# Hybrid block: indexed attention, state-space branch, gates, feed-forward

A Trainium2 kernel in Tile, and a series of changes to it. Each change is traced through the code, then its result is given.

The kernel keeps 256 tokens as two row blocks and multiplies them by streamed weights, splitting each fp32 operand into a high and a low part and adding three products in PSUM. `feed` loads weight tiles of up to 2048 columns into `wraw`, copies their high parts on Activation and their low parts on the Vector engine, and hands them to `mixed`, which uses seven products per pair of K-tiles in some quads and plain products elsewhere. Side jobs (attention, state-space steps, operand sums) are generators advanced by `tick`, whose rules hold back all but their `FREES` steps during seven-product chunks. The tensor and Activation engines follow the code's order between `manual_schedule` and `manual.close()`; Tile orders everything else by data and by the slots of each tag. Gates, the attention branch, the output projection and the feed-forward part follow.

## The inputs

The reference program's inputs, by name, type and shape:

~~~text
x: float32 [1, 256, 2048]
w_in: float32 [1, 2048, 14480]
w_gate: float32 [1, 2048, 4096]
w_attn_branch: float32 [1, 2048, 2048]
w_ssm_branch: float32 [1, 4096, 2048]
w_out: float32 [1, 2048, 2048]
conv_w: float32 [1, 4, 6144]
conv_b: float32 [1, 6144]
dt_bias: float32 [1, 64]
a_log: float32 [1, 64]
d_skip: float32 [1, 64]
g_ssm_norm: float32 [1, 4096]
g_mix: float32 [1, 2048]
g_ffn: float32 [1, 2048]
w_ffn_in: float32 [1, 2048, 11264]
w_ffn_out: float32 [1, 5632, 2048]
g_final: float32 [2048]
~~~

## The kernel

This version passes the check below. Parts that the changes do not touch are left out, as marked.

~~~python
import math
from contextlib import ExitStack, nullcontext
import concourse.bass as bass
import concourse.tile as tile
from concourse import mybir
from concourse._compat import with_exitstack
F32 = mybir.dt.float32
F32R = mybir.dt.float32r
AF = mybir.ActivationFunctionType
ALU = mybir.AluOpType
AX = mybir.AxisListType
P = 128
S = 256
T = S // P
D = 2048
KT = D // P
HD = 128
NH = 16
NKV = 4
NIDX = 16
IDX = 64
TOPK = 64
W_SSM = 4096
GROUPS = 8
SH = 64
HPG = SH // GROUPS
DFF = 5632
NPAIR = DFF // 512
EPS = 1e-6
NEG_VIS = -3.0e38
NEG_SEL = -3.4028e38
NEG_BIAS = -1.0e30
PAIR_GROUPS = ((0, 4, (1, 1, 1, 0)), (4, 8, (1, 1, 1, 0)), (8, 11, None))
QUADS = (1, 1, 1, 0)
MIXES = (
    ((0, 0, 0, 0), ()),
    ((1, 1, 0, 0), ((2, 0), (2, 1), (0, 0), (1, 0), (0, 1), (1, 1), (3, 0), (3, 1))),
    ((1, 1, 1, 0), ((3, 0), (3, 1), (0, 0), (1, 0), (2, 0), (0, 1), (1, 1), (2, 1))),
    ((1, 1, 1, 0), ((3, 0), (3, 1), (0, 1), (0, 0), (1, 0), (2, 0), (1, 1), (2, 1))),
)
START = 4
THREE = (10,)
FOUR = (16,)
NHL = 5
AHEAD = 60
PLAIN = 2
def mix_of(block):
    return MIXES[0 if block < PLAIN else 2 if block in THREE else 3 if block in FOUR else 1]
BANK, FREES, LATER = range(3)
C_GM = 0
C_CW = 16
C_CB = 208
C_GF = 256
C_GS = 272
C_DS = 304
C_N = 336
K_ID = 0
K_TRI = 128
K_T = 256
K_CA = 256
K_SA = 384
K_CI = 512
K_SI = 576
K_V0 = 640
K_V1 = 768
K_N = 1024
@with_exitstack
def hybrid_block(ctx, tc, xt, x, consts, cols, heads, gfin, w_a, w_i, w_m, w_g, w_ab, w_sb, w_o, w_f1, w_f2, out):
    nc = tc.nc
    cp = ctx.enter_context(tc.tile_pool(name="cp", bufs=1))
    wraw = ctx.enter_context(tc.tile_pool(name="wraw", bufs=3))
    whi = ctx.enter_context(tc.tile_pool(name="whi", bufs=NHL))
    wlo = ctx.enter_context(tc.tile_pool(name="wlo", bufs=NHL))
    big = ctx.enter_context(tc.tile_pool(name="big", bufs=11))
    mid = ctx.enter_context(tc.tile_pool(name="mid", bufs=8))
    ev = ctx.enter_context(tc.tile_pool(name="ev", bufs=4))
    sm = ctx.enter_context(tc.tile_pool(name="sm", bufs=2))
    smx_ctx = ctx.enter_context(ExitStack())
    smx = smx_ctx.enter_context(tc.tile_pool(name="smx", bufs=2))
    dp = ctx.enter_context(tc.tile_pool(name="dp", bufs=1, space=bass.MemoryType.DRAM))
    uop = smx_ctx.enter_context(tc.tile_pool(name="uop", bufs=1))
    pctx = ctx.enter_context(ExitStack())
    mm = pctx.enter_context(tc.tile_pool(name="mm", bufs=4, space=bass.MemoryType.PSUM))
    trp = pctx.enter_context(tc.tile_pool(name="trp", bufs=4, space=bass.MemoryType.PSUM))
    uid = [0]
    def nm(s):
        uid[0] += 1
        return f"{s}_{uid[0]}"
    def big_t(shape, dt=F32, name="b"):
        return big.tile(shape, dt, tag="s8", name=nm(name))
    def mid_t(shape, dt=F32, name="m"):
        return mid.tile(shape, dt, tag="s4", name=nm(name))
    def ev_t(shape, name):
        return ev.tile(shape, F32, tag="ev", name=nm(name))
    def tr_t(shape, name="tr"):
        return trp.tile(shape, F32, tag="tr", name=nm(name))
    def sd_t(shape, name="sd"):
        return trp.tile(shape, F32, tag="tr", name=nm(name))
    PRE = 3000
    hi_ops = []
    xt_sb = [big_t([P, 8, S], name="xt") for _ in range(2)]
    def load_xt(k0, k1):
        i = k0 // 8
        nc.sync.dma_start(xt_sb[i][:, k0 % 8 : k0 % 8 + k1 - k0, :], xt[:, k0:k1, :])
    kc = cp.tile([P, K_T], F32, name="kc")
    tabs = mid_t([P, K_N - K_T], name="tabs")
    colp = cp.tile([P, C_N], F32, name="colp")
    headp = cp.tile([SH, 2], F32, name="headp")
    ident = kc[:, K_ID : K_ID + P]
    tri = kc[:, K_TRI : K_TRI + P]
    neg_half = cp.tile([P, T], F32, name="neg_half")
    nc.gpsimd.memset(neg_half, -0.5)
    nc.scalar.activation(cp.tile([P, T], F32, name="early"), neg_half, AF.Copy)
    def ccol(base, i):
        return colp[:, base + i : base + i + 1]
    def rstd_of(ssq, n, name, eng=nc.gpsimd):
        w = ssq.shape[1]
        v = sm.tile([P, w], F32, tag="rv", name=nm("rv"))
        eng.tensor_scalar(v, ssq, 1.0 / n, EPS, ALU.mult, ALU.add)
        r = sm.tile([P, w], F32, tag=name, name=nm(name))
        nc.gpsimd.tensor_tensor(r, v, neg_half[:, :w], ALU.pow)
        q = sm.tile([P, w], F32, tag="rq", name=nm("rq"))
# ... lines 123 to 131 left out
    def hl_tiles():
        return whi.tile([P, 1024], F32R, tag="hi", name=nm("hi")), wlo.tile([P, 1024], F32R, tag="lo", name=nm("lo"))
    def gemm(w, first, N, nk, lhs, before=None, late=0):
        ps = [mm.tile([P, 512], F32, tag="mm", name=nm("mm")) if before is None else tr_t([P, 512], "mm") for _ in range(T)]
        held = []
        def one(t, kt, rh, rl):
            lh, ll = lhs(kt, t)
            o = ps[t][:, :N]
            nc.tensor.matmul(o, lh, rh, start=(kt == 0), stop=False)
            nc.tensor.matmul(o, lh, rl, start=False, stop=False)
            nc.tensor.matmul(o, ll, rh, start=False, stop=(kt == nk - 1))
        kt = 0
        for c in range(nk // 4):
            if before is not None:
                before(c)
            with tc.high_priority(PRE):
                raw = wraw.tile([P, 4, 512], F32, tag="raw", name=nm("raw"))
                rawf = raw.rearrange("p k n -> p (k n)")
                if before is None or c > 0:
                    nc.sync.dma_start(rawf[:, : 4 * N], w[first + c])
                else:
                    for q in range(2):
                        first_load = nc.sync.dma_start(rawf[:, q * N : (q + 1) * N], w[first][:, q * N : (q + 1) * N])
            if before is not None and c == 0:
                with tc.issue_after(first_load.ins):
                    before(0, 1)
                    with tc.high_priority(PRE):
                        nc.sync.dma_start(rawf[:, 2 * N : 4 * N], w[first][:, 2 * N : 4 * N])
            for h in range(2):
                src = rawf[:, 2 * h * N : 2 * (h + 1) * N]
                with tc.high_priority(PRE):
                    if nk - late <= kt < nk - 8:
                        hi, lo = mid_t([P, 1024], F32R, name="hi"), mid_t([P, 1024], F32R, name="lo")
                    else:
                        hi, lo = hl_tiles()
                    step = N if before is not None and kt == 0 else 2 * N
                    for q in range(0, 2 * N, step):
                        o = slice(q, q + step)
                        hi_ops.append(nc.scalar.activation(hi[:, o], src[:, o], AF.Copy))
                        nc.vector.tensor_tensor(lo[:, o], src[:, o], hi[:, o].bitcast(F32), ALU.subtract)
                for k in range(2):
                    rh = hi[:, k * N : (k + 1) * N]
                    rl = lo[:, k * N : (k + 1) * N]
                    for t in range(T):
                        if t > 0 and kt >= nk - late:
                            held.append((t, kt, rh, rl))
                        else:
                            one(t, kt, rh, rl)
                    kt += 1
        for a in held:
            one(*a)
        return ps
    def split(dst_hi, dst_lo, src, g=None):
        if g is None:
            nc.scalar.activation(dst_hi, src, AF.Copy)
            nc.vector.tensor_tensor(dst_lo, src, dst_hi.bitcast(F32), ALU.subtract)
        else:
            nc.scalar.activation(dst_hi, src, AF.Copy, scale=g)
            nc.vector.scalar_tensor_tensor(dst_lo, src, g, dst_hi.bitcast(F32), ALU.mult, ALU.subtract)
    def trans_split(src, dst_hi, dst_lo, gbase=None):
        for h in range(2):
            tp = tr_t([P, 2, S])
            for c in range(2):
                for t in range(T):
                    o = (2 * h + c) * P
                    nc.tensor.transpose(tp[:, c, t * P : (t + 1) * P], src(t, o), ident)
            if gbase is None:
                split(dst_hi[:, 2 * h : 2 * h + 2, :], dst_lo[:, 2 * h : 2 * h + 2, :], tp)
            else:
                for c in range(2):
                    k = 2 * h + c
                    split(dst_hi[:, k, :], dst_lo[:, k, :], tp[:, c, :], colp[:, gbase + k : gbase + k + 1])
    ua = [big_t([P, 2, 8, P], F32R, name="ua") for _ in range(4)]
    def xt_of(k):
        return xt_sb[k // 8][:, k % 8, :]
# ... lines 207 to 219 left out
    def lhs_u(k, t):
        q, j = divmod(k, 4)
        return ua[q][:, 0, 2 * j + t, :], ua[q][:, 1, 2 * j + t, :]
    def lhs_of(hi, lo):
        def f(k, t):
            i, j = divmod(k, 8)
            return hi[i][:, j, t * P : (t + 1) * P], lo[i][:, j, t * P : (t + 1) * P]
        return f
    def lhs_quads(tiles):
        def f(k, t):
            a = tiles[k // 4]
            return a[:, 0, k % 4, t * P : (t + 1) * P], a[:, 1, k % 4, t * P : (t + 1) * P]
        return f
    wzf = smx.tile([P, 512], F32, tag="rtmp", name="wz")[:, :256]
# ... lines 234 to 244 left out
    onec = cp.tile([P, 1], F32, name="onec")
    nc.gpsimd.memset(onec, 1.0)
    rstd = cp.tile([P, T], F32, name="rstd")
    def rs(t):
        return rstd[:, t : t + 1]
    rope = smx.tile([P, 384], F32, tag="rope", bufs=1, name="rope")
    def rope_apply(dst, src, t, nh, half):
# ... lines 252 to 254 left out
        tmp = smx.tile([P, 512], F32, tag="rtmp", name=nm("rtmp"))
# ... lines 256 to 268 left out
    widx = smx.tile([P, T, NIDX], F32, tag="widx", bufs=1, name="widx")
    dcols = cp.tile([P, 4, SH], F32, name="dcols")
    acum_d = dp.tile([SH, 384], F32, name="acum_d")
    kbd_h = mid_t([P, 2, S], F32R, name="kbdh")
    kbd_l = mid_t([P, 2, S], F32R, name="kbdl")
    isc = [cp.tile([P, P * (t + 1)], F32, name=f"isc{t}") for t in range(T)]
    inits = [tabs[:, K_V0 - K_T : K_V0 - K_T + P], tabs[:, K_V1 - K_T : K_V1 - K_T + S]]
    seen = [False] * T
    def operand_sums(f):
        sub = lambda o, a, b: nc.vector.tensor_tensor(o, a, b, ALU.subtract)
        nc.vector.tensor_tensor(f[:, 4, :], f[:, 1, :], f[:, 3, :], ALU.add)
        sub(f[:, 5, :], f[:, 4, :], f[:, 0, :])
        sub(f[:, 6, :], f[:, 2, :], f[:, 5, :])
        sub(f[:, 7, :], f[:, 0, :], f[:, 1, :])
    us = uop.tile([P, 2, 2, 3, P], F32R, name="us")
    us = [us[:, 0], us[:, 1]]
    uf = []
    for q in range(2):
        f = big_t([P, 8, P], name="uf")
        uf.append(f)
        for k in range(2):
            o = f[:, 2 * k : 2 * k + 2, :].rearrange("p t n -> p (t n)")
            nc.scalar.activation(o, xt_of(4 * q + k), AF.Copy, scale=ccol(C_GM, 4 * q + k))
        operand_sums(f)
        split(us[q][:, 0], us[q][:, 1], f[:, 4:7, :])
    manual = ctx.enter_context(ExitStack())
    manual.enter_context(tc.manual_schedule(engines={mybir.EngineType.PE, mybir.EngineType.Activation}))
    clock, events, count = [0], [], [0]
    sevens, closing = [False], [False]
    def plan_step(job, n):
        n, kind = n if isinstance(n, tuple) else (n, BANK)
        count[0] += 1
        events.append((clock[0] + n, count[0], kind, job))
    def advance(job):
        try:
            plan_step(job, next(job["steps"]))
        except StopIteration:
            job["done"] = True
    def job_of(steps):
        job = {"steps": steps, "done": False}
        advance(job)
        return job
    def finish(job, till=lambda: False):
        while not job["done"] and not till():
            events[:] = [e for e in events if e[3] is not job]
            advance(job)
    def tick(n):
        clock[0] += n
        flush()
        pump()
        fired = False
        for e in sorted(events, key=lambda e: e[:2]):
            if e[0] > clock[0] or e not in events or e[2] != FREES and sevens[0] or e[2] == BANK and (fired or closing[0]):
                continue
            events.remove(e)
            fired = fired or e[2] == BANK
            advance(e[3])
    chunks = []
    def mixed_chunks(w, first, N, mix):
        return [(w, first + 2 * q + part, N, bool(mix[0][q] and part == 0)) for q, part in mix[1]]
    for i in range(2 + GROUPS + 1 + NKV):
        chunks += [(w_m, 8 * i + c, 512, False) for c in range(8)] if i < PLAIN else mixed_chunks(w_m, 8 * i, 512, mix_of(i))
        if i == 2:
            chunks += mixed_chunks(w_i, 0, 384, MIXES[1])
        if 3 <= i <= 2 + GROUPS:
            chunks += [(w_sb, 4 * (i - 3) + c, 512, False) for c in range(4)]
    for i in range(2):
        chunks += mixed_chunks(w_g, 8 * i, 512, mix_of(15 + i))
    ready = {}
    room = [NHL]
    lows = []
    newest = [None]
    def flush():
        for f in lows:
            f()
        lows.clear()
    def feed():
        raws = []
        def load(n):
            w, i, N, _ = chunks[n]
            raw = wraw.tile([P, 4, 512], F32, tag="raw", name=nm("raw")).rearrange("p k n -> p (k n)")
            with tc.high_priority(PRE):
                nc.sync.dma_start(raw[:, : 4 * N], w[i])
            raws.append(raw)
        load(0)
        load(1)
        for n, (w, i, N, seven) in enumerate(chunks):
            raw = raws.pop(0)
            b = ready[n] = {}
            def part(src, *keys):
                w = src.shape[1]
                hi, lo = (v[:, :w] for v in hl_tiles())
                nc.scalar.activation(hi, src, AF.Copy)
                flush()
                def low():
                    newest[0] = nc.vector.tensor_tensor(lo, src, hi.bitcast(F32), ALU.subtract).ins
                lows.append(low)
                u = w // len(keys)
                for j, k in enumerate(keys):
                    b[k] = hi[:, j * u : (j + 1) * u], lo[:, j * u : (j + 1) * u]
            def ask():
                while room[0] == 0:
                    yield
                room[0] -= 1
            tile_of = lambda j, m=1: raw[:, j * N : (j + m) * N]
            if seven:
                yield from ask()
                flush()
                ta, tb = (mid_t([P, 1024], name="ts")[:, : 2 * N] for _ in range(2))
                nc.vector.tensor_tensor(ta, tile_of(2, 2), tile_of(1, 2), ALU.subtract)
                part(tile_of(0, 2), 0, 1)
                if n + 2 < len(chunks):
                    load(n + 2)
                yield from ask()
                part(ta, 4, 5)
                nc.vector.tensor_tensor(tb[:, :N], tile_of(3), ta[:, :N], ALU.subtract)
                nc.vector.tensor_tensor(tb[:, N:], tile_of(0), tb[:, :N], ALU.subtract)
                yield from ask()
                part(tb, 6, 7)
                yield from ask()
# ... lines 389 to 396 left out
    def pump():
        next(feeder, None)
    at = [0]
    def operand(n, key):
        if key not in ready.get(n, ()):
            pump()
        flush()
        return ready[n][key]
    def give():
        room[0] += 1
        pump()
    def products(ps, left, alloc, a, uses):
        begun = set()
        for c, b in uses:
            if c not in ps:
                ps[c] = alloc(c)
                begun.add(c)
        for x, part in ((a[0], 0), (a[0], 1), (a[1], 0)):
            for c, b in uses:
                left[c] -= 1
                nc.tensor.matmul(ps[c], x, b[part], start=c in begun, stop=left[c] == 0)
                begun.discard(c)
    def plain_chunk(ps, left, alloc, a_of, n, cuts, edge, done=None, close=False):
        steps = [(k, t) for k in range(2) for t in range(T)]
        if edge:
            steps.sort(key=lambda u: u[1])
        for k, t in steps:
            hi, lo = operand(n, k)
            products(ps, left, alloc, a_of(k, t), [((t, i), (hi[:, o : o + m], lo[:, o : o + m])) for i, (o, m) in enumerate(cuts)])
            if t == T - 1:
                give()
            if done is not None and k == 1:
                done(t)
            closing[0] = close and (k, t) >= (0, 1)
            tick(6)
        closing[0] = False
    def bank(n):
        return lambda c: mm.tile([P, 512], F32, tag="mm", name=nm("mm"))[:, :n]
    def plain(nk, N, lhs, done):
        ps = {}
        left = {(t, i): 3 * nk for t in range(T) for i in range(2)}
        for c in range(nk // 2):
            n = at[0]
            at[0] += 1
            first, last = c == 0, c == nk // 2 - 1
            plain_chunk(ps, left, bank(N), lambda k, t: lhs(2 * c + k, t), n, ((0, N), (N, N)), first or last,
                        (lambda t: done(t, ps[t, 0], ps[t, 1])) if last else None)
    last_add = [None]
    third = None
    def mixed(block=None, alloc=ev_t, N=512, scaled=False):
        mix, order = MIXES[1] if block is None else mix_of(block)
        n7 = sum(mix)
        left = {1: 3 * n7, 5: 3 * n7, 6: 3 * n7, 7: 3 * n7, (1, 1): 3 * (KT - 2 * n7)}
        left.update({c: 3 * (KT - n7) for c in ((0, 0), (0, 1), (1, 0))})
        ps, x = {}, {}
        get = lambda c: tr_t([P, 512], f"p{c}")[:, :N] if isinstance(c, int) else bank(N)(c)
        def add(o, i, v):
            last_add[0] = nc.vector.tensor_tensor(x[o], ps[i], x[v], ALU.add).ins
        def done(t):
            for i, o in enumerate(((1, 2), (3, 4))[t]):
                if i == 0 and scaled:
                    last_add[0] = nc.vector.scalar_tensor_tensor(x[o], ps[t, i], rs(t), x[o], ALU.mult, ALU.add).ins
                else:
                    add(o, (t, i), o)
        made = 0
        for j, (q, part) in enumerate(order):
            n = at[0]
            at[0] += 1
            if not (mix[q] and part == 0):
                k0 = 0 if not mix[q] and part == 0 else 4
                last = j == len(order) - 1
                if last and scaled:
                    for t in range(T):
                        nc.scalar.activation(x[2 * t + 1], x[2 * t + 1], AF.Copy, scale=rs(t))
                plain_chunk(ps, left, get, lambda k, t: op_u(q, k0 + 2 * k + t), n, ((0, N), (N, N)), j == 0 or last, done if last else None, j + 1 < len(order) and mix[order[j + 1][0]] and order[j + 1][1] == 0)
                continue
            finish(third if mix[2] else operands)
            sevens[0] = True
            made += 1
            for m, (c, l, r) in enumerate(((1, 0, 1), ((0, 0), 2, 0), (7, 1, 5), (5, 8, 4), (6, 9, 6), ((1, 0), 3, 7), ((0, 1), 12, 3))):
                products(ps, left, get, op_u(q, 13 if l == 1 and q == 2 else l), [(c, operand(n, r))])
                if m % 2 or m == 6:
                    give()
                if made == n7:
                    if c == 1:
                        xa, xb = alloc([P, T, 512], name="xa"), alloc([P, T, 512], name="xb")
                        x.update({1: xa[:, 0, :N], 3: xa[:, 1, :N], 2: xb[:, 0, :N], 4: xb[:, 1, :N]})
                        nc.scalar.activation(x[1], ps[1], AF.Copy)
                    elif c == 6:
                        add(2, 6, 1)
                        add(3, 7, 2)
                        add(4, 5, 3)
                        add(2, 5, 2)
                tick(3)
            sevens[0] = made < n7
        return (x[1], x[3]), (x[2], x[4])
    def index_pairs(tok, npair, h0):
        for pr in range(npair):
            tq = tr_t([P, S])
            for t in range(T):
                nc.tensor.transpose(tq[:, t * P : (t + 1) * P], tok[:, t, pr * P : (pr + 1) * P], ident)
            tmp = mid_t([P, 2, S], F32R, name="qtmp")
            qh, ql = tmp[:, 0, :], tmp[:, 1, :]
            nc.scalar.activation(qh, tq, AF.Copy)
            yield (3, FREES)
            nc.vector.tensor_tensor(ql, tq, qh.bitcast(F32), ALU.subtract)
            yield 15
            for t in range(T):
                n = P * (t + 1)
                dots = sd_t([P, 2, S])
                tt = slice(t * P, (t + 1) * P)
                nc.tensor.matmul(dots[:, :, :n], qh[:, tt], kbd_h[:, :, :n], start=True, stop=False)
                nc.tensor.matmul(dots[:, :, :n], qh[:, tt], kbd_l[:, :, :n], start=False, stop=False)
                nc.tensor.matmul(dots[:, :, :n], ql[:, tt], kbd_h[:, :, :n], start=False, stop=True)
                rl = smx.tile([P, 2, S], F32, tag="rtmp", name=nm("relu"))
                nc.scalar.activation(rl[:, :, :n], dots[:, :, :n], AF.Relu)
# ... lines 513 to 519 left out
    def head_steps():
        raw = big_t([P, T, 400], name="rawa")
        for t in range(T):
            nc.scalar.activation(raw[:, t, :], ps_a[t][:, :400], AF.Copy)
        yield (6, FREES)
        sq2 = sm.tile([P, T, 2], F32, tag="sq2", bufs=1, name="sq2")
        xin = [big_t([P, D], name="xin") for _ in range(T)]
        for t in range(T):
            nc.scalar.dma_start(xin[t], x[t * P : (t + 1) * P, :])
# ... lines 529 to 534 left out
        ssq = sm.tile([P, T], F32, tag="ssq", name="ssq_x")
# ... lines 536 to 608 left out
    def operand_steps():
        for q, f in enumerate(uf):
            nc.scalar.activation(ua[q][:, 0, 1, :], f[:, 7, :], AF.Copy)
        yield (6, FREES)
        for q, f in enumerate(uf):
            nc.vector.tensor_tensor(ua[q][:, 1, 1, :], f[:, 7, :], ua[q][:, 0, 1, :].bitcast(F32), ALU.subtract)
    def third_steps():
# ... lines 616 to 629 left out
        yield (6, LATER)
    def op_u(q, i):
        if i < 8:
            return ua[q][:, 0, i, :], ua[q][:, 1, i, :]
        j = {8: 0, 9: 1, 12: 2, 13: 3}[i]
        return us[q][:, 0, j, :], us[q][:, 1, j, :]
    def index_steps(v):
# ... lines 637 to 646 left out
        for t in range(T):
            for r in range(TOPK // 8):
                m8 = sm.tile([P, 8], F32, tag="m8", name=nm("m8"))
# ... lines 650 to 679 left out
    def convs(v, cb, dst):
        for n in range(2):
            yield 6
            yield from conv_steps(v[n], cb + n, dst[:, 4 * n : 4 * n + 4, :])
    bT = big_t([P, 8, S], name="bT")
    cT = big_t([P, 8, S], name="cT")
    def plain_u():
        xa, xb = ev_t([P, T, 512], name="xa"), ev_t([P, T, 512], name="xb")
        def done(t, *banks):
            for v, p in zip((xa, xb), banks):
                nc.scalar.activation(v[:, t, :], p, AF.Copy, scale=rs(t))
        plain(KT, 512, lhs_u, done)
        return (xa[:, 0, :], xa[:, 1, :]), (xb[:, 0, :], xb[:, 1, :])
# ... lines 693 to 697 left out
    def paced(v):
        return nc.gpsimd.tensor_copy(sm.tile([P, 1], F32, tag="pace", bufs=1, name=nm("pace")), v[:, 0:1]).ins
    first_e = paced(v[0][0])
    first_x = []
    acc_d = dp.tile([S, D], F32, name="acc_d")
    def decay_steps(g, Es):
        for q in range(2):
            E = big_t([P, 4, 384], name="E")
# ... lines 706 to 715 left out
        cbm = smx.tile([P, 384], F32, tag="cbm", bufs=1, name=nm("cbm"))
# ... lines 717 to 732 left out
    def decay(g):
        Es = []
        decays[g] = Es, job_of(decay_steps(g, Es))
    def ssm_steps(g, xk, z, res):
# ... lines 737 to 801 left out
        part = smx.tile([P, 512], F32, tag="rtmp", name=nm("ysq"))[:, :S]
# ... lines 803 to 807 left out
        sq = sm.tile([P, T], F32, tag="ssq", name=nm("ssq"))
        nc.vector.tensor_copy(sq, sqp)
        res.append(rstd_of(sq, 512, "rsg"))
    def ssm_out(g, job, res):
        finish(job, lambda: res)
        yh, yl = res[:2]
        for nb in range(0, 4, 2):
            part = big_t([P, T, 1024], name="sums")
            def done(t, *banks):
                finish(job)
                for n, p in enumerate(banks):
                    nc.scalar.activation(part[:, t, n * 512 : (n + 1) * 512], p, AF.Copy, scale=res[2][:, t : t + 1])
                d = acc_d[t * P : (t + 1) * P, nb * 512 : (nb + 2) * 512]
                if g == 0:
                    nc.gpsimd.dma_start(d, part[:, t, :])
                else:
                    nc.gpsimd.dma_start(d, part[:, t, :], accum_op=ALU.add)
# ... lines 825 to 844 left out
    def heads_T(tok, dst):
        for h in range(2):
            tp = tr_t([P, 2, S])
            for c in range(2):
                for t in range(T):
                    o = (2 * h + c) * P
                    nc.tensor.transpose(tp[:, c, t * P : (t + 1) * P], tok[:, t, o : o + P], ident)
            nc.scalar.activation(dst[:, 2 * h : 2 * h + 2, :], tp, AF.Copy)
            yield 6
    vh = big_t([P, 2, T, 512], F32R, name="vh")
    kTt = mid_t([P, 4, S], name="kT")
    def key_steps(k, v):
        kt_ = mid_t([P, T, 512], name="ktok")
        for t in range(T):
            rope_apply(kt_[:, t, :], k[t], t, 4, 64)
            yield (6, FREES)
            nc.scalar.activation(vh[:, 0, t, :], v[t], AF.Copy, scale=rs(t))
            yield (3, FREES)
            nc.vector.scalar_tensor_tensor(vh[:, 1, t, :], v[t], rs(t), vh[:, 0, t, :].bitcast(F32), ALU.mult, ALU.subtract)
            yield (3, FREES)
        yield 6
        yield from heads_T(kt_, kTt)
# ... lines 867 to 874 left out
    def attn_steps(j, q, sg):
# ... lines 876 to 884 left out
        for t in range(T):
# ... lines 886 to 898 left out
            mx = sm.tile([P, 4], F32, tag="mx", name=nm("mx"))
            top = nc.vector.tensor_reduce(mx, sc, AX.X, ALU.max, negate=True)
            den = sm.tile([P, 4], F32, tag="den", name=nm("den"))
# ... lines 902 to 914 left out
        def spread(t, s):
            tp = tr_t([P, 512])
            for h in range(4):
                nc.tensor.transpose(tp[:, h * P : (h + 1) * P], scs[t][0][:, h, s * P : (s + 1) * P], ident)
            pT = pTs[t, s] = mid_t([P, 2, 512], F32R, name="pT")
            nc.scalar.activation(pT[:, 0, :], tp, AF.Copy)
            yield (6, FREES)
            nc.vector.tensor_tensor(pT[:, 1, :], tp, pT[:, 0, :].bitcast(F32), ALU.subtract)
        def values(t):
            av = sd_t([P, 4, P], name="av")
            avf = av.rearrange("p h q -> p (h q)")
            jd = slice(j * HD, (j + 1) * HD)
            for s in range(t + 1):
                pT = pTs[t, s]
                nc.tensor.matmul(avf, vh[:, 0, s, jd], pT[:, 0, :], start=(s == 0), stop=False)
                nc.tensor.matmul(avf, vh[:, 0, s, jd], pT[:, 1, :], start=False, stop=False)
                nc.tensor.matmul(avf, vh[:, 1, s, jd], pT[:, 0, :], start=False, stop=(s == t))
            i, o = divmod(4 * j, 8)
            yh, yl = (v[i][:, o : o + 4, t * P : (t + 1) * P] for v in (ya_hi, ya_lo))
            nc.scalar.activation(yh, av, AF.Copy)
            yield (6, FREES)
            nc.vector.tensor_tensor(yl, av, yh.bitcast(F32), ALU.subtract)
        yield from spread(0, 0)
        yield 6
        yield from spread(1, 0)
        yield 6
        yield from spread(1, 1)
        yield 6
        yield from values(0)
        yield 6
        yield from values(1)
        yield (48, LATER)
        for t in range(T):
            a = acc[t][:, j * 512 : (j + 1) * 512]
            with tc.issue_after(top.ins):
                nc.vector.tensor_tensor(a, a, sg[t], ALU.mult)
    def load_acc(j):
        c = slice(j * 512, (j + 1) * 512)
        for t in range(T):
            nc.gpsimd.dma_start(acc[t][:, c], acc_d[t * P : (t + 1) * P, c])
    load_acc(0)
    for j in range(NKV):
        v = mixed(3 + GROUPS + j)
        if j + 1 < NKV:
            with tc.issue_after(paced(v[0][0])):
                load_acc(j + 1)
        attn = job_of(attn_steps(j, *v))
    sga = []
    for nb in range(0, 4, 2):
        gate = mixed(3 + GROUPS + NKV + nb // 2, ev_t if nb == 0 else mid_t)
        if nb == 2:
            finish(attn)
        for v in gate:
            for t in range(T):
                nc.scalar.activation(v[t], v[t], AF.Sigmoid, scale=rs(t))
            sga.append(v)
    manual.close()
    smx_ctx.close()
    xtra = [ctx.enter_context(tc.tile_pool(name="xtra", bufs=1, reuse_waits="tile"))]
    lhs_ya = lhs_of(ya_hi, ya_lo)
    mT = []
    for nb in range(4):
        ps = gemm(w_ab, 4 * nb, 512, KT, lhs_ya)
        sg = sga[nb]
        for t in range(T):
            a = acc[t][:, nb * 512 : (nb + 1) * 512]
            nc.vector.tensor_tensor(sg[t], ps[t], sg[t], ALU.mult)
            nc.vector.tensor_tensor(a, a, sg[t], ALU.add)
        m = big_t([P, 2, 4, S], F32R, name="mT")
        trans_split(lambda t, c: acc[t][:, nb * 512 + c : nb * 512 + c + P], m[:, 0], m[:, 1])
        mT.append(m)
    shifted = [None]
    def quad_steps(q):
        f = big_t([P, 16, P], name="opf")
        for h in range(2):
            tp = tr_t([P, 2, S])
            for c in range(2):
                for t in range(T):
                    o = (4 * q + 2 * h + c) * P
                    nc.tensor.transpose(tp[:, c, t * P : (t + 1) * P], h_sb[t][:, o : o + P], ident)
            for c in range(2):
                k = 2 * h + c
                shifted[0] = nc.scalar.activation(
                    f[:, 2 * k : 2 * k + 2, :], tp[:, c, :].rearrange("p (t n) -> p t n", t=T), AF.Copy, scale=ccol(C_GF, 4 * q + k)
                ).ins
        yield None
        sub = lambda o, a, b: nc.vector.tensor_tensor(o, a, b, ALU.subtract)
        pairs = f[:, 0:8, :].rearrange("p (k t) n -> p k t n", t=T)
        if QUADS[q]:
            nc.vector.tensor_tensor(f[:, 8, :], f[:, 1, :], f[:, 3, :], ALU.add)
            sub(f[:, 9, :], f[:, 8, :], f[:, 0, :])
            sub(f[:, 1, :], f[:, 0, :], f[:, 1, :])
            sub(f[:, 12, :], f[:, 2, :], f[:, 9, :])
            sub(f[:, 10:12, :], pairs[:, 2:4, 0, :], pairs[:, 2:4, 1, :])
        else:
            sub(f[:, 8:12, :], pairs[:, :, 0, :], pairs[:, :, 1, :])
        a = big_t([P, 2, 8, P], F32R, name="opa")
        b = mid_t([P, 2, 4, P], F32R, name="opb")
        split(a[:, 0], a[:, 1], f[:, 0:8, :])
        split(b[:, 0], b[:, 1], f[:, 8:12, :])
        if QUADS[q]:
            split(ext[:, q, 0, :], ext[:, q, 1, :], f[:, 12, :])
        def get(i):
            if i < 8:
                return a[:, 0, i, :], a[:, 1, i, :]
            if i < 12:
                return b[:, 0, i - 8, :], b[:, 1, i - 8, :]
            return ext[:, q, 0, :], ext[:, q, 1, :]
        yield get
    def halves(raw, cuts):
        out = {}
        for i, n in cuts:
            hi, lo = (v[:, : n * 512] for v in hl_tiles())
            src = raw[:, i : i + n, :].rearrange("p k n -> p (k n)")
            nc.scalar.activation(hi, src, AF.Copy)
            low = nc.vector.tensor_tensor(lo, src, hi.bitcast(F32), ALU.subtract)
            out["low"] = low.ins
            for j in range(n):
                out[i + j] = hi[:, j * 512 : (j + 1) * 512], lo[:, j * 512 : (j + 1) * 512]
        return out
    nts = [0]
    def fetch(w, i, seven):
        with tc.high_priority(PRE):
            raw = wraw.tile([P, 4, 512], F32, tag="raw", name=nm("raw"))
            nc.sync.dma_start(raw.rearrange("p k n -> p (k n)"), w[i])
            if not seven:
                return halves(raw, ((0, 2), (2, 2)))
            b = halves(raw, ((0, 2),))
            nts[0] += 1
            ta = mid_t([P, 2, 512], name="ta")
            tb = mid_t([P, 2, 512], name="tb") if nts[0] % 2 else xtra[0].tile([P, 2, 512], F32, tag="tb", name=nm("tb"))
# ... lines 1046 to 1058 left out
    sq4 = sm.tile([P, T, 4], F32, tag="sq4", name="sq4_h")
# ... lines 1060 to 1079 left out
    ssq2 = sm.tile([P, T], F32, tag="ssq", name="ssq_h")
    nc.vector.tensor_reduce(ssq2, sq4, AX.X, ALU.add)
    rstd2 = cp.tile([P, T], F32, name="rstd2")
    nc.vector.tensor_copy(rstd2, rstd_of(ssq2, D, "rs0"))
    pctx.close()
    mm = ctx.enter_context(tc.tile_pool(name="mmf", bufs=7, space=bass.MemoryType.PSUM, reuse_waits="tile"))
    trp = ctx.enter_context(tc.tile_pool(name="trf", bufs=1, space=bass.MemoryType.PSUM, reuse_waits="tile"))
    sq5 = sm.tile([P, T, 5], F32, tag="sq5", bufs=1, name="sq5")
    def block7(w, first, quads, get, ahead=None, after=None):
# ... lines 1089 to 1095 left out
        def prod(i, a, b):
            start = i not in ps
            if start:
                ps[i] = tr_t([P, 512], "p8") if i == 8 else mm.tile([P, 512], F32, tag="mm", name=nm(f"p{i}"))
            with tc.issue_after(after) if i == 8 and start else nullcontext():
                for j, (x, y) in enumerate(((a[0], b[0]), (a[0], b[1]), (a[1], b[0]))):
                    left[i] -= 1
                    nc.tensor.matmul(ps[i], x, y, start=start and j == 0, stop=left[i] == 0)
# ... lines 1104 to 1132 left out
    def act_ops(src, seven, ext):
        a = big_t([P, 2, 8, P], F32R, name="act")
        f = xtra[0].tile([P, 7, P], F32, tag="f", name=nm("actf")) if seven else None
        for h in range(2):
# ... lines 1137 to 1152 left out
            else:
                split(a[:, 0, 4 * h : 4 * h + 4, :], a[:, 1, 4 * h : 4 * h + 4, :], tv)
        def get(i):
            if i < 8:
                return a[:, 0, i, :], a[:, 1, i, :]
            j = {8: 0, 9: 1, 12: 2}[i]
            for (eh, el), o, n in ext:
                if o <= j < o + n:
                    return eh[:, j - o, :], el[:, j - o, :]
        return get, a, ins.ins
    def pair(p, seven, ext):
# ... lines 1164 to 1181 left out
        return act_ops(lambda t, o: (x2, x3)[t][:, o : o + P], seven, ext)
    def down7(first, quads, gets, after):
        for b in range(2):
            ps = block7(w_f2, first + 2 * len(quads) * b, quads, lambda q, i: gets[q](i), None, after)
# ... lines 1186 to 1188 left out
            def to_h(t, n, v):
                hv = h_sb[t][:, (2 * b + n) * 512 : (2 * b + n + 1) * 512]
                nc.vector.tensor_tensor(hv, hv, v, ALU.add)
# ... lines 1192 to 1206 left out
    for p0, p1, quads in PAIR_GROUPS:
        end = p1 == NPAIR
        acts = []
        if quads is not None:
            exb = big_t([P, 2, 8, P], F32R, name="actx")
            exs = xtra[0].tile([P, 2, 1, P], F32R, tag="ax", name=nm("actx"))
# ... lines 1213 to 1229 left out
        def lhs_a(k, t):
            return acts[k // 4][0](2 * (k % 4) + t)
# ... lines 1232 to 1244 left out
    for t in range(T):
        ssq3 = sm.tile([P, 1], F32, tag="ssq3", name=nm("ssq3"))
# ... lines 1247 to 1255 left out
def _layout(inp):
    import numpy as np
    def f(name):
        return np.asarray(inp[name])
    def pack(w, cols, k0=0, k1=None):
        b = w[k0:k1, cols[0] : cols[1]]
        n = cols[1] - cols[0]
        c = b.shape[0] // 512
        return b.reshape(c, 4, 128, n).transpose(0, 2, 1, 3).reshape(c, 128, 4 * n)
    x = f("x")[0]
    w_in = f("w_in")[0]
    wg, wab, wsb, wo = f("w_gate")[0], f("w_attn_branch")[0], f("w_ssm_branch")[0], f("w_out")[0]
    wf1, wf2 = f("w_ffn_in")[0], f("w_ffn_out")[0]
    a = {}
    a["xt"] = np.ascontiguousarray(x.reshape(S, KT, P).transpose(2, 1, 0))
    a["x"] = np.ascontiguousarray(x)
    tok = np.arange(S, dtype=np.float32)
# ... lines 1273 to 1285 left out
    a["consts"] = cst
    a["cols"] = np.ascontiguousarray(np.concatenate([
        f("g_mix")[0].reshape(KT, P).T, f("conv_w")[0].reshape(4 * 48, P).T, f("conv_b")[0].reshape(48, P).T,
        f("g_ffn")[0].reshape(KT, P).T, f("g_ssm_norm")[0].reshape(32, P).T,
        np.repeat(f("d_skip")[0], 64).reshape(32, P).T], axis=1))
    a["heads"] = np.ascontiguousarray(np.stack([f("dt_bias")[0], f("a_log")[0]], axis=1))
    a["gfin"] = np.ascontiguousarray(f("g_final"))
    def pack2(n0, n1):
        b = np.concatenate([n0, n1], axis=1)
        n = b.shape[1]
        return b.reshape(-1, 2, 128, n).transpose(0, 2, 1, 3).reshape(-1, 128, 2 * n)
    def blocks(w, k0=0, k1=None):
        return np.concatenate([pack2(w[k0:k1, s : s + 512], w[k0:k1, s + 512 : s + 1024]) for s in range(0, D, 1024)])
    def pack7(n0, n1, quads):
        t = []
        for q, seven in enumerate(quads):
            r = [(n0[k * 128 : (k + 1) * 128], n1[k * 128 : (k + 1) * 128]) for k in range(4 * q, 4 * q + 4)]
            t.append(np.concatenate([r[1][0], r[0][0], r[0][1], r[1][1]] if seven else [*r[0], *r[1]], axis=1))
            t.append(np.concatenate([*r[2], *r[3]], axis=1))
        return np.stack(t)
    wa = np.concatenate([w_in[:, 3840:4176], w_in[:, 14416:14480]], axis=1)
    a["w_a"] = np.ascontiguousarray(pack(wa, (0, 400)))
    a["w_i"] = pack7(w_in[:, 3072:3456], w_in[:, 3456:3840], MIXES[1][0])
    u_cols = lambda s: w_in[:, s : s + 512]
    pairs = [(u_cols(12368), u_cols(12880)), (u_cols(13392), u_cols(13904))]
    pairs += [(u_cols(8272 + 512 * g), u_cols(4176 + 512 * g)) for g in range(GROUPS)]
    pairs += [(u_cols(2048), u_cols(2560))]
    pairs += [(u_cols(512 * j), wg[:, 2048 + 512 * j : 2560 + 512 * j]) for j in range(NKV)]
    a["w_m"] = np.concatenate([pack7(*p, mix_of(i)[0]) for i, p in enumerate(pairs)])
    a["w_g"] = np.concatenate([pack7(wg[:, b : b + 512], wg[:, b + 512 : b + 1024], mix_of(15 + i)[0]) for i, b in enumerate(range(0, D, 1024))])
    a["w_ab"] = np.concatenate([pack(wab, (s, s + 512)) for s in range(0, D, 512)])
    a["w_sb"] = np.concatenate([blocks(wsb, 512 * g, 512 * (g + 1)) for g in range(GROUPS)])
    a["w_o"] = np.concatenate([pack(wo, (s, s + 512)) for s in range(0, D, 512)])
    a["w_f1"] = np.concatenate([
        pack7(wf1[:, 512 * p : 512 * (p + 1)], wf1[:, DFF + 512 * p : DFF + 512 * (p + 1)], QUADS) for p in range(NPAIR)])
    a["w_f2"] = np.concatenate([
        pack7(wf2[512 * p0 : 512 * p1, b : b + 512], wf2[512 * p0 : 512 * p1, b + 512 : b + 1024], quads)
        for p0, p1, quads in PAIR_GROUPS if quads is not None for b in range(0, D, 1024)
    ] + [pack(wf2, (s, s + 512), 512 * PAIR_GROUPS[-1][0], DFF) for s in range(0, D, 512)])
    return a
def kernel(**inputs):
    import numpy as _np
    import concourse.bacc as _bacc
    import concourse.tile as _tile
    from concourse import mybir as _mybir
    from concourse.bass_utils import run_bass_kernel_spmd as _run
    nc = _bacc.Bacc("TRN2", target_bir_lowering=False, num_devices=1, dynamic_dma_scratch_size=4096)
    arrays, args = {}, []
    for name, a in _layout(inputs).items():
        arrays[f"in_{name}_dram"] = a
        args.append(nc.dram_tensor(f"in_{name}_dram", a.shape, _mybir.dt.from_np(a.dtype), kind="ExternalInput").ap())
    args.append(nc.dram_tensor("out_0_dram", (S, D), _mybir.dt.float32, kind="ExternalOutput").ap())
    with _tile.TileContext(nc, schedule_with_timeline_sim=True) as tc:
        hybrid_block(tc, *args)
    r = _run(nc, [arrays], core_ids=[0])
    return _np.asarray(r.results[0]["out_0_dram"]).reshape(1, S, D)
~~~

## The check

Each version is built for the chip and then run in the instruction-level simulator with its race detector on. The run must end, and the outputs must be finite and agree with the reference within bounds. A version can fail by a data race (a PSUM bank conflict among them), a semaphore race, a deadlock, NaN or inf, wrong values, a read of memory that it has not written, or a refusal by the build. The simulator fills memory that was never written with NaN and refuses most reads of bytes that still belong to an earlier tile. Tile gives a tile its slot at its first write; tiles of one tag take their slots in the order in which the code first writes them, while other ready work may be reordered; a deadlock over slots is found when the kernel is built.

## Change 1, to the kernel above

This one passes the check and is taken as given; a later change starts from it.

~~~diff
--- before.py
+++ after.py
@@ -38,6 +38,11 @@
     ((1, 1, 1, 0), ((3, 0), (3, 1), (0, 0), (1, 0), (2, 0), (0, 1), (1, 1), (2, 1))),
     ((1, 1, 1, 0), ((3, 0), (3, 1), (0, 1), (0, 0), (1, 0), (2, 0), (1, 1), (2, 1))),
 )
+BRANCH = (
+    ((1,1,0,0), ((2, 0), (2, 1), (0, 0), (1, 0), (0, 1), (1, 1), (3, 0), (3, 1))),
+    ((1,1,1,0), ((3, 0), (3, 1), (0, 0), (1, 0), (2, 0), (0, 1), (1, 1), (2, 1))),
+)
+PACE = (12, 6, 12, 6)
 START = 4
 THREE = (10,)
 FOUR = (16,)
@@ -443,8 +448,9 @@
                         (lambda t: done(t, ps[t, 0], ps[t, 1])) if last else None)
     last_add = [None]
     third = None
-    def mixed(block=None, alloc=ev_t, N=512, scaled=False):
-        mix, order = MIXES[1] if block is None else mix_of(block)
+    def mixed(block=None, alloc=ev_t, N=512, scaled=False, plan=None, op=None, sums=None):
+        mix, order = plan or (MIXES[1] if block is None else mix_of(block))
+        op = op or op_u
         n7 = sum(mix)
         left = {1: 3 * n7, 5: 3 * n7, 6: 3 * n7, 7: 3 * n7, (1, 1): 3 * (KT - 2 * n7)}
         left.update({c: 3 * (KT - n7) for c in ((0, 0), (0, 1), (1, 0))})
@@ -468,9 +474,9 @@
                 if last and scaled:
                     for t in range(T):
                         nc.scalar.activation(x[2 * t + 1], x[2 * t + 1], AF.Copy, scale=rs(t))
-                plain_chunk(ps, left, get, lambda k, t: op_u(q, k0 + 2 * k + t), n, ((0, N), (N, N)), j == 0 or last, done if last else None, j + 1 < len(order) and mix[order[j + 1][0]] and order[j + 1][1] == 0)
+                plain_chunk(ps, left, get, lambda k, t: op(q, k0 + 2 * k + t), n, ((0, N), (N, N)), j == 0 or last, done if last else None, j + 1 < len(order) and mix[order[j + 1][0]] and order[j + 1][1] == 0)
                 continue
-            finish(third if mix[2] else operands)
+            finish(sums or (third if mix[2] else operands))
             sevens[0] = True
             made += 1
             for m, (c, l, r) in enumerate(((1, 0, 1), ((0, 0), 2, 0), (7, 1, 5), (5, 8, 4), (6, 9, 6), ((1, 0), 3, 7), ((0, 1), 12, 3))):
~~~

## Change 2, on top of change 1

~~~diff
--- before.py
+++ after.py
@@ -339,6 +339,8 @@
             chunks += [(w_sb, 4 * (i - 3) + c, 512, False) for c in range(4)]
     for i in range(2):
         chunks += mixed_chunks(w_g, 8 * i, 512, mix_of(15 + i))
+    for i in range(2):
+        chunks += mixed_chunks(w_ab, 8 * i, 512, BRANCH[i])
     ready = {}
     room = [NHL]
     lows = []
@@ -480,7 +482,7 @@
             sevens[0] = True
             made += 1
             for m, (c, l, r) in enumerate(((1, 0, 1), ((0, 0), 2, 0), (7, 1, 5), (5, 8, 4), (6, 9, 6), ((1, 0), 3, 7), ((0, 1), 12, 3))):
-                products(ps, left, get, op_u(q, 13 if l == 1 and q == 2 else l), [(c, operand(n, r))])
+                products(ps, left, get, op(q, 13 if op is op_u and l == 1 and q == 2 else l), [(c, operand(n, r))])
                 if m % 2 or m == 6:
                     give()
                 if made == n7:
@@ -974,26 +976,83 @@
             for t in range(T):
                 nc.scalar.activation(v[t], v[t], AF.Sigmoid, scale=rs(t))
             sga.append(v)
+    uy = {}
+    def branch_sums(quads):
+        for q in quads:
+            f = mid_t([P, 8, P], name="yf")
+            i, o = divmod(4 * q, 8)
+            yh, yl = (v[i][:, o : o + 2, :].rearrange("p k n -> p (k n)") for v in (ya_hi, ya_lo))
+            nc.vector.tensor_tensor(f[:, 0:4, :].rearrange("p k n -> p (k n)"), yh.bitcast(F32), yl.bitcast(F32), ALU.add)
+            operand_sums(f)
+            u = mid_t([P, 2, 4, P], F32R, name="uy")
+            uy[q] = u
+            yield (3, FREES)
+            nc.scalar.activation(u[:, 0], f[:, 4:8, :], AF.Copy)
+            yield (3, FREES)
+            nc.vector.tensor_tensor(u[:, 1], f[:, 4:8, :], u[:, 0].bitcast(F32), ALU.subtract)
+            yield (3, FREES)
+    def branch_op(plan):
+        def op(q, i):
+            j = {8: 0, 9: 1, 12: 2, 1: 3}.get(i)
+            if plan[0][q] and j is not None:
+                return uy[q][:, 0, j, :], uy[q][:, 1, j, :]
+            k, t = divmod(i, T)
+            k += 4 * q
+            v = (x[k // 8][:, k % 8, t * P : (t + 1) * P] for x in (ya_hi, ya_lo))
+            return tuple(v)
+        return op
+    mT = []
+    def gated(nb, v, t):
+        sg = sga[nb]
+        a = acc[t][:, nb * 512 : (nb + 1) * 512]
+        nc.vector.tensor_tensor(sg[t], v[t], sg[t], ALU.mult)
+        nc.vector.tensor_tensor(a, a, sg[t], ALU.add)
+    def branch_out():
+        m = big_t([P, 2, 4, S], F32R, name="mT")
+        mT.append(m)
+        return m
+    def turned(nb, m, h):
+        tp = tr_t([P, 2, S])
+        for c in range(2):
+            for t in range(T):
+                o = nb * 512 + (2 * h + c) * P
+                nc.tensor.transpose(tp[:, c, t * P : (t + 1) * P], acc[t][:, o : o + P], ident)
+        nc.scalar.activation(m[:, 0, 2 * h : 2 * h + 2, :], tp, AF.Copy)
+        yield (3, FREES)
+        nc.vector.tensor_tensor(m[:, 1, 2 * h : 2 * h + 2, :], tp, m[:, 0, 2 * h : 2 * h + 2, :].bitcast(F32), ALU.subtract)
+    def branch_steps(nb, v):
+        yield PACE[2]
+        for i in range(2):
+            for t in range(T):
+                with tc.issue_after(newest[0]):
+                    gated(nb + i, v[i], t)
+                yield PACE[3]
+            m = branch_out()
+            yield PACE[0]
+            for h in range(2):
+                yield from turned(nb + i, m, h)
+                yield PACE[1]
+    for i, plan in enumerate(BRANCH):
+        sums = job_of(branch_sums([q for q in range(4) if plan[0][q] and q not in uy]))
+        v = mixed(plan=plan, op=branch_op(plan), sums=sums)
+        if i == 0:
+            turn = job_of(branch_steps(0, v))
+    finish(turn)
     manual.close()
     smx_ctx.close()
     xtra = [ctx.enter_context(tc.tile_pool(name="xtra", bufs=1, reuse_waits="tile"))]
-    lhs_ya = lhs_of(ya_hi, ya_lo)
-    mT = []
-    for nb in range(4):
-        ps = gemm(w_ab, 4 * nb, 512, KT, lhs_ya)
-        sg = sga[nb]
-        for t in range(T):
-            a = acc[t][:, nb * 512 : (nb + 1) * 512]
-            nc.vector.tensor_tensor(sg[t], ps[t], sg[t], ALU.mult)
-            nc.vector.tensor_tensor(a, a, sg[t], ALU.add)
-        m = big_t([P, 2, 4, S], F32R, name="mT")
-        trans_split(lambda t, c: acc[t][:, nb * 512 + c : nb * 512 + c + P], m[:, 0], m[:, 1])
-        mT.append(m)
+    for i in range(2):
+        for t in range(T):
+            gated(2 + i, v[i], t)
+        m = branch_out()
+        trans_split(lambda t, c: acc[t][:, (2 + i) * 512 + c : (2 + i) * 512 + c + P], m[:, 0], m[:, 1])
     shifted = [None]
     def quad_steps(q):
         f = big_t([P, 16, P], name="opf")
-        for h in range(2):
-            tp = tr_t([P, 2, S])
+        tps = [tr_t([P, 2, S]) for _ in range(2)]
+        if q == 3:
+            tps.reverse()
+        for h, tp in enumerate(tps):
             for c in range(2):
                 for t in range(T):
                     o = (4 * q + 2 * h + c) * P
@@ -1319,7 +1378,7 @@
     pairs += [(u_cols(512 * j), wg[:, 2048 + 512 * j : 2560 + 512 * j]) for j in range(NKV)]
     a["w_m"] = np.concatenate([pack7(*p, mix_of(i)[0]) for i, p in enumerate(pairs)])
     a["w_g"] = np.concatenate([pack7(wg[:, b : b + 512], wg[:, b + 512 : b + 1024], mix_of(15 + i)[0]) for i, b in enumerate(range(0, D, 1024))])
-    a["w_ab"] = np.concatenate([pack(wab, (s, s + 512)) for s in range(0, D, 512)])
+    a["w_ab"] = np.concatenate([pack7(wab[:, b : b + 512], wab[:, b + 512 : b + 1024], BRANCH[i][0]) for i, b in enumerate(range(0, D, 1024))])
     a["w_sb"] = np.concatenate([blocks(wsb, 512 * g, 512 * (g + 1)) for g in range(GROUPS)])
     a["w_o"] = np.concatenate([pack(wo, (s, s + 512)) for s in range(0, D, 512)])
     a["w_f1"] = np.concatenate([
~~~

The change computes the attention-branch product in two `mixed` calls fed by repacked `w_ab` chunks, with `branch_sums` operands and paced gating, and makes `quad_steps` request both of its transpose tiles ahead, swapped for `q == 3`. Two things are to be checked: whether `ev` has free slots when the second call first writes `xa` and `xb`, and whether `branch_op` returns, for each index, the operand that the `pack7` order of `w_ab` pairs with it.

`ev` has four slots. When the second call starts, at clock C, they hold the first gate pair and the first call's `xa` and `xb`; `finish(attn)` has ended the attention pair. `turn` is due at C+12. The plan opens with plain chunks (3, 0) and (3, 1), four ticks of 6 each, and `closing` covers only the last three ticks of (3, 1). At C+12 and C+18 `gated(0, v[0], t)` is issued for both `t`, the last use of the gate's `xa` and of the first call's `xa`. `newest[0]` is then a low part whose `hi` copy precedes the new `xa` copy on Activation. Two slots come free for the new pair.

`pack7` puts (k1, n0), (k0, n0), (k0, n1), (k1, n1) in a seven tile. `op` returns the `ya` tiles (k, t) = (0, 0), (1, 0), (1, 1) for 0, 2, 3. For 8, 9, 12, 1 it returns rows `f[4]` to `f[7]` of `operand_sums`, the factors `op_u` keeps there. Indices 4 to 7 give K-tiles 2 and 3, the second packed tile. Every product meets its weight.

Verdict: it passes the check.

Result: the version passed the check.

## Change 3, on top of change 2

~~~diff
--- before.py
+++ after.py
@@ -482,7 +482,7 @@
             sevens[0] = True
             made += 1
             for m, (c, l, r) in enumerate(((1, 0, 1), ((0, 0), 2, 0), (7, 1, 5), (5, 8, 4), (6, 9, 6), ((1, 0), 3, 7), ((0, 1), 12, 3))):
-                products(ps, left, get, op(q, 13 if op is op_u and l == 1 and q == 2 else l), [(c, operand(n, r))])
+                products(ps, left, get, op_u(q, 13 if l == 1 and q == 2 else l), [(c, operand(n, r))])
                 if m % 2 or m == 6:
                     give()
                 if made == n7:
@@ -1041,18 +1041,23 @@
     manual.close()
     smx_ctx.close()
     xtra = [ctx.enter_context(tc.tile_pool(name="xtra", bufs=1, reuse_waits="tile"))]
-    for i in range(2):
-        for t in range(T):
-            gated(2 + i, v[i], t)
-        m = branch_out()
-        trans_split(lambda t, c: acc[t][:, (2 + i) * 512 + c : (2 + i) * 512 + c + P], m[:, 0], m[:, 1])
+    lhs_ya = lhs_of(ya_hi, ya_lo)
+    mT = []
+    for nb in range(4):
+        ps = gemm(w_ab, 4 * nb, 512, KT, lhs_ya)
+        sg = sga[nb]
+        for t in range(T):
+            a = acc[t][:, nb * 512 : (nb + 1) * 512]
+            nc.vector.tensor_tensor(sg[t], ps[t], sg[t], ALU.mult)
+            nc.vector.tensor_tensor(a, a, sg[t], ALU.add)
+        m = big_t([P, 2, 4, S], F32R, name="mT")
+        trans_split(lambda t, c: acc[t][:, nb * 512 + c : nb * 512 + c + P], m[:, 0], m[:, 1])
+        mT.append(m)
     shifted = [None]
     def quad_steps(q):
         f = big_t([P, 16, P], name="opf")
-        tps = [tr_t([P, 2, S]) for _ in range(2)]
-        if q == 3:
-            tps.reverse()
-        for h, tp in enumerate(tps):
+        for h in range(2):
+            tp = tr_t([P, 2, S])
             for c in range(2):
                 for t in range(T):
                     o = (4 * q + 2 * h + c) * P
~~~

The change makes the seven products of `mixed` read `op_u` again and replaces the tail after `manual.close()` with the four-pass `gemm` loop over `w_ab`, keeping both branch `mixed` calls. Two things are to be checked: whether the packed order of `w_ab` is the one `gemm` indexes, and whether the seven products of the branch blocks read operands built from `ya_hi` and `ya_lo`.

`gemm(w_ab, 4 * nb, 512, KT, lhs_ya)` reads tile `first + c` and multiplies its four 512-column slices by K-tiles 4c to 4c+3, all for column block `nb`. `_layout` still builds `w_ab` with `pack7`. Tile 0 there holds (K-tile 1, block 0), (0, 0), (0, 1), (1, 1), and tile 1 holds K-tiles 2, 2, 3, 3 of blocks 0, 1, 0, 1. For `nb = 0` the first slice thus multiplies K-tile 1's weights by K-tile 0 of `ya`, and the pass never reaches quads 2 and 3. Both layouts are 16 tiles of 128 by 2048, so the build accepts this.

The seven products call `op_u`, which returns `ua` and `us`; `us` was split from sums of `xt_of`, scaled block input. Of the products in these blocks, only those of the plain chunks use `op` and read `ya_hi` and `ya_lo`. The first call's result mixes both sources, and `gated` adds it to blocks 0 and 1 of `acc`. This fault acts first, as `turn` ends before the loop; the loop then multiplies the overwritten `sga[0]` and `sga[1]` by the mispaired products. `mT`, and so the output, carries wrong values.

Verdict: it gives wrong values.

Result: the version gave wrong values.

~~~text
output 0 (1, 256, 2048): relative error 1.039e-01 (under 2e-2 is asked for); farthest at (0, 72, 221): 5.1030988693237305 for 3.701185703277588
~~~

## Change 4, on top of change 2

~~~diff
--- before.py
+++ after.py
@@ -39,8 +39,8 @@
     ((1, 1, 1, 0), ((3, 0), (3, 1), (0, 1), (0, 0), (1, 0), (2, 0), (1, 1), (2, 1))),
 )
 BRANCH = (
-    ((1,1,0,0), ((2, 0), (2, 1), (0, 0), (1, 0), (0, 1), (1, 1), (3, 0), (3, 1))),
-    ((1,1,1,0), ((3, 0), (3, 1), (0, 0), (1, 0), (2, 0), (0, 1), (1, 1), (2, 1))),
+    ((1,1,1,0), ((3, 0), (3, 1), (0, 1), (0, 0), (1, 0), (2, 0), (1, 1), (2, 1))),
+    ((1,1,1,1), ((0, 1), (0, 0), (1, 0), (2, 0), (3, 0), (1, 1), (2, 1), (3, 1))),
 )
 PACE = (12, 6, 12, 6)
 START = 4
~~~

The change gives the first `BRANCH` plan three seven-product quads and the second four, with new chunk orders. Two things are to be checked: whether `mid` can hold the `uy` tiles together with `yf`, `ts` and the second gate pair, and whether the `tick` rules let `turn` release `ev` slots before the second block's `xa` and `xb` are first written.

`mid` has eight slots and the second gate pair takes two. The first plan makes `uy` for quads 0, 1 and 2, the second adds only quad 3, so `uy` reaches four. Each `yf` is last read by its quad's subtract, and `tb` is first written after `part(ta, 4, 5)`, when `ta` needs one more subtract and its low part. Before `uy[3]` is written that is two gates, three `uy`, one `yf` and one `ts` tile: seven, with one left. `mid` holds.

`ev` has four slots: the first gate pair and the first call's `xa` and `xb`, all awaiting `gated`. `turn` is due 12 units into the second call. Its only plain chunk before the sevens is (0, 1), whose first tick stands at 6; the other three are `closing`, and `sevens[0]` bars BANK events through (3, 0). There Activation must write the new `xa` with no slot free.

The first `gated` follows in chunk (1, 1), behind `newest[0]`. That low part needs a `hi` copy emitted by a `give()` after the `xa` copy, and Activation keeps the code's order. `xa` waits for `gated`, `gated` waits through `hi` for `xa`, and the build stops.

Verdict: it deadlocks.

Result: the version deadlocked.

~~~text
DeadlockException: Deadlock detected!
Tile xa_1905_9840 (needed by I-9842, InstActivation from kernel.py::492) is waiting for a slot of tag 'ev' of pool 'ev' (bufs=4); all of that tag's slots are held by xa_1659_8682, xa_1834_9534, xb_1660_8683, xb_1835_9535.
Tile raw_1935_10052 (needed by I-10053, InstDMACopy from kernel.py::156) is waiting for a slot of tag 'raw' of pool 'wraw' (bufs=3); all of that tag's slots are held by raw_1884_9749, raw_1895_9793, raw_1904_9834.
If the tiles on a line above must be live at the same time, raise bufs= for their tag or give some of them another tag.
  line 1403, in kernel: with _tile.TileContext(nc, schedule_with_timeline_sim=True) as tc:
~~~

## Change 5, on top of change 2

~~~diff
--- before.py
+++ after.py
@@ -1041,18 +1041,23 @@
     manual.close()
     smx_ctx.close()
     xtra = [ctx.enter_context(tc.tile_pool(name="xtra", bufs=1, reuse_waits="tile"))]
-    for i in range(2):
-        for t in range(T):
-            gated(2 + i, v[i], t)
-        m = branch_out()
-        trans_split(lambda t, c: acc[t][:, (2 + i) * 512 + c : (2 + i) * 512 + c + P], m[:, 0], m[:, 1])
+    lhs_ya = lhs_of(ya_hi, ya_lo)
+    mT = []
+    for nb in range(4):
+        ps = gemm(w_ab, 4 * nb, 512, KT, lhs_ya)
+        sg = sga[nb]
+        for t in range(T):
+            a = acc[t][:, nb * 512 : (nb + 1) * 512]
+            nc.vector.tensor_tensor(sg[t], ps[t], sg[t], ALU.mult)
+            nc.vector.tensor_tensor(a, a, sg[t], ALU.add)
+        m = big_t([P, 2, 4, S], F32R, name="mT")
+        trans_split(lambda t, c: acc[t][:, nb * 512 + c : nb * 512 + c + P], m[:, 0], m[:, 1])
+        mT.append(m)
     shifted = [None]
     def quad_steps(q):
         f = big_t([P, 16, P], name="opf")
-        tps = [tr_t([P, 2, S]) for _ in range(2)]
-        if q == 3:
-            tps.reverse()
-        for h, tp in enumerate(tps):
+        for h in range(2):
+            tp = tr_t([P, 2, S])
             for c in range(2):
                 for t in range(T):
                     o = (4 * q + 2 * h + c) * P
~~~

The change replaces the tail after `manual.close()` with a four-pass `gemm` loop over `w_ab` that gates `acc` and rebuilds `mT`, and restores the `quad_steps` loop, keeping both branch `mixed` calls and `branch_steps`. Two things are to be checked: whether each block of `acc` receives its gated product exactly once from an unmodified `sga`, and whether `gemm` reads `w_ab` in the order in which `_layout` packs it.

`branch_steps(0, v)` calls `gated(nb + i, v[i], t)` for blocks 0 and 1, and `finish(turn)` completes it before the new loop. `gated` writes in place: `sg[t]` becomes product times gate and is added to `acc`. The loop then takes the same `sga[0]` and `sga[1]`, multiplies them by `ps` and adds again. With p the first product and g the gate, blocks 0 and 1 receive p·g + ps·p·g instead of p·g. Blocks 2 and 3 receive one term, but from `ps`; the second call's `v` is dropped.

`gemm` pairs the four slices of tile 4·`nb` + c with K-tiles 4c to 4c+3 of column block `nb`. `pack7` stores (K-tile 1, block 0), (0, 0), (0, 1), (1, 1) in tile 0, so K-tile 0 of `ya` meets K-tile 1's weights, and pass 0 covers quads 0 and 1 of two blocks.

The packing fault is silent, since the array still has 16 tiles of 128 by 2048. The second addition enters blocks 0 and 1 first, in passes 0 and 1; blocks 2 and 3 are spoiled by the packing alone. `mT` is transposed from this `acc`, and the output is wrong.

Verdict: it gives wrong values.

Result: the version gave wrong values.

~~~text
output 0 (1, 256, 2048): relative error 4.910e-02 (under 2e-2 is asked for); farthest at (0, 197, 1087): 3.1967341899871826 for 3.908315896987915
~~~
